# A change to a kernel

A Trainium2 kernel in raw Bass. Each change is traced through the code before it is run; then its result is given, and at the end why.

## The inputs

From the reference program:

~~~python
D_MODEL = 1024
BATCH = 1
SEQ = 256
DEPTH = 1
DEC_BATCH = 1
DEC_SEQ = 256
PAST_LEN = 128
GRID_W = 64
NA_HEADS = 8
NA_HEAD_DIM = 64
NA_WIDTH = NA_HEADS * NA_HEAD_DIM
NA_ROWS = 8
NA_COLS = 16
NA_KEY_COLS = 2 * NA_COLS
SG_WIDTH = 512
SG_GROUPS = 4
SG_GROUP_DIM = SG_WIDTH // SG_GROUPS
SG_CHUNK = 128
CV_WIDTH = 512
CV_KERNEL = 31
IN_WIDTH = 3 * NA_WIDTH + 2 * SG_WIDTH + 2 * CV_WIDTH
SPLIT_POINTS = (NA_WIDTH, 2 * NA_WIDTH, 3 * NA_WIDTH, 3 * NA_WIDTH + SG_WIDTH,
                3 * NA_WIDTH + 2 * SG_WIDTH, 3 * NA_WIDTH + 2 * SG_WIDTH + CV_WIDTH)
N_BRANCH = 3
N_EXPERTS = 16
N_GROUPS = 4
EXPERTS_PER_GROUP = N_EXPERTS // N_GROUPS
TOP_K = 2
EXPERT_FF = 512
ALPHA = (2 * DEPTH) ** 0.25
BETA = (8 * DEPTH) ** -0.25
LN_EPS = 1e-5
NEG_INF = -1e30
kernel_name = "hybrid_na_sgmlp_conv_moe_encoder"
~~~

The reference program's inputs, by name, type and shape:

~~~text
x_prompt: float32 [1, 256, 1024]
x_sample: float32 [1, 256, 1024]
emb_ln_g: float32 [1024]
emb_ln_b: float32 [1024]
w_in: float32 [1, 1024, 3584]
b_in: float32 [1, 3584]
w_gate: float32 [1, 1024, 3072]
b_gate: float32 [1, 3072]
rpb: float32 [1, 8, 15, 31]
w_a_o: float32 [1, 512, 1024]
sg_ln_g: float32 [1, 512]
sg_ln_b: float32 [1, 512]
w_s: float32 [1, 4, 128, 128]
b_s: float32 [1, 4, 128]
w_b_o: float32 [1, 512, 1024]
conv_w: float32 [1, 31, 512]
conv_b: float32 [1, 512]
cv_ln_g: float32 [1, 512]
cv_ln_b: float32 [1, 512]
w_c_o: float32 [1, 512, 1024]
w_o: float32 [1, 1024, 1024]
b_o: float32 [1, 1024]
ln1_g: float32 [1, 1024]
ln1_b: float32 [1, 1024]
w_router: float32 [1024, 16]
b_router: float32 [16]
w_e1: float32 [1, 16, 1024, 512]
w_e3: float32 [1, 16, 1024, 512]
w_e2: float32 [1, 16, 512, 1024]
ln2_g: float32 [1, 1024]
ln2_b: float32 [1, 1024]
~~~

## The kernel

This version passes the check below. Parts that the changes do not touch are left out, as marked.

~~~python
from contextlib import ExitStack
import concourse.bass as bass
from concourse import mybir
P = 128
F32 = mybir.dt.float32
F32R = mybir.dt.float32r
I32 = mybir.dt.int32
ALU = mybir.AluOpType
ACT = mybir.ActivationFunctionType
AX = mybir.AxisListType
D = 1024
DC = D // P
T = 512
TT = T // P
SEQ = 256
W = 512
WC = W // P
# ... lines 18 to 23 left out
SHIFT = (0, -8, -16)
TAPS = 31
HALO = TAPS // 2
EXPERTS = 16
# ... lines 28 to 30 left out
EPS = 1e-5
QSCALE = 64 ** -0.5
RAW = 6
MORE = 6
# ... lines 35 to 39 left out
C_IDENT, C_BEFORE, C_IOTA, C_ONES = 0, 128, 256, 384
C_TOKEN = 512
C_HIGHER = 516
C_MASK = 532
C_ALL = C_MASK + 3 * KCOLS
# ... lines 45 to 51 stand in the diff
    def __init__(self):
        self.used, self.full, self.at = [0] * 8, [0] * 8, {}
    def use(self, name, bank, unit=None):
        self.loop(1, 0, [(name, bank, unit)])
    def loop(self, times, units, uses):
        used, full = list(self.used), list(self.full)
        for name, bank, unit in uses:
            self.at[name] = [bank, used[bank], full[bank], unit, units]
            used[bank] += 1
            full[bank] += unit is None
        for name, bank, _ in uses:
            self.at[name] += [used[bank] - self.used[bank], full[bank] - self.full[bank]]
        self.used = [a + (b - a) * times for a, b in zip(self.used, used)]
        self.full = [a + (b - a) * times for a, b in zip(self.full, full)]
def plan_banks():
# ... lines 67 to 76 left out
    for t in range(TT):
        b.use(("vsg", t), 4 + t, U_VSG + 3)
    for c in range(WC):
        b.use(("q", c), 4 + 2 * (c % 2), U_QK + 2 * c)
        b.use(("k", c), 5 + 2 * (c % 2), U_QK + 2 * c + 1)
    for g in range(8):
        b.use(("scores", g), g % 2)
        b.use(("probsT", g), 2)
        b.use(("attended", g), 3)
# ... lines 86 to 100 stand in the diff
    for t in range(TT):
        for h in range(2):
            b.use(("x1T", t, h), 2 * t + h)
    b.use("router", 0)
    b.use("r_s", 2)
    b.use("position", 1)
    return b
M_H1, M_H3, M_Y, M_XT, M_HT, M_INFO = 0, 1, 2, 4, 6, 7
def encoder_layer(nc, A, out_prompt, out_sample):
# ... lines 110 to 112 left out
    def sem(name):
        return ctx.enter_context(nc.semaphore(name))
    x0_dram = nc.dram_tensor("x0_scratch", (T, D), F32).ap()
    v_dram = nc.dram_tensor("v_scratch", (T, W), F32).ap()
    rpb_dram = nc.dram_tensor("rpb_scratch", (QCOLS, A["rpb"].shape[1] * A["rpb"].shape[2] * A["rpb"].shape[3]),
# ... lines 118 to 120 left out
    def sb(stack, name, shape, dt=F32):
        return stack.enter_context(nc.sbuf_tensor(name, [P] + shape, dt))
# ... lines 123 to 126 left out
    vec = sb(ctx, "vec", [V_ALL])
    conv_col = sb(ctx, "conv_col", [TAPS, WC])
    stats = sb(ctx, "stats", [TT, 2, 6])
    mv = sb(ctx, "mv", [TT, 2])
    rstd = sb(ctx, "rstd", [TT])
    var_eps = sb(ctx, "var_eps", [TT])
    minus_half = sb(ctx, "minus_half", [TT])
# ... lines 134 to 139 left out
    before = const[:, C_BEFORE:C_BEFORE + P]
    iota = const[:, C_IOTA:C_IOTA + P]
    ones = const[:, C_ONES:C_ONES + P]
    token = const[:, C_TOKEN:C_TOKEN + TT]
    mix = ExitStack()
    xT_hi = sb(mix, "xT_hi", [DC, T], F32R)
    xT_lo = sb(mix, "xT_lo", [DC, T], F32R)
    branch_hi = [sb(mix, f"branch{n}_hi", [WC, T], F32R) for n in range(2)]
    branch_lo = [sb(mix, f"branch{n}_lo", [WC, T], F32R) for n in range(2)]
    conv_in = sb(mix, "conv_in", [WC, 2, SEQ + 2 * HALO])
    conv = sb(mix, "conv", [WC, T])
# ... lines 151 to 154 left out
    bias = sb(early, "bias", [WC, 4, P])
    probs = sb(early, "probs", [2, W])
# ... lines 157 to 160 left out
    sg_g = sb(early, "sg_g", [W])
    sg_b = sb(early, "sg_b", [W])
    bv = sb(early, "bv", [W])
    bvs = sb(early, "bvs", [W])
    tmp = sb(early, "tmp", [2, W])
    conv_odd = sb(early, "conv_odd", [W])
    early.close()
    first = ExitStack()
    x_in = sb(first, "x_in", [TT, D])
    rows_v = sb(first, "rows_v", [P])
    rows_c = sb(first, "rows_c", [P])
    w_s = sb(first, "w_s_in", [4, P])
    first.close()
    late = ExitStack()
    mT_hi = sb(late, "mT_hi", [DC, T], F32R)
# ... lines 176 to 185 stand in the diff
    ln1_g = sb(residual, "ln1_g", [D])
    ln1_b = sb(residual, "ln1_b", [D])
    b_o = sb(residual, "b_o", [D])
    emb_g = sb(residual, "emb_g", [D])
    emb_b = sb(residual, "emb_b", [D])
    residual.close()
    moe = ExitStack()
    raw_rows = sb(moe, "raw_rows", [MORE, UNIT])
    ln2_g = sb(moe, "ln2_g", [D])
# ... lines 195 to 249 left out
    unit_used = sem("unit_used")
    psum_full = [sem(f"psum_full{b}") for b in range(8)]
    psum_free = [sem(f"psum_free{b}") for b in range(8)]
    dve_step = sem("dve_step")
    pool_step = sem("pool_step")
    pool_go = sem("pool_go")
    halo_zero = sem("halo_zero")
    var_ready = sem("var_ready")
    rstd_ready = sem("rstd_ready")
    x0_normal = sem("x0_normal")
# ... lines 260 to 267 stand in the diff
    max_ready = sem("max_ready")
    exp_done = sem("exp_done")
    probs_ready = sem("probs_ready")
    attn_hi = sem("attn_hi")
# ... lines 272 to 275 left out
    gated_lo = sem("gated_lo")
    conv_ready = sem("conv_ready")
    centred = sem("centred")
    squared = sem("squared")
    conv_root = sem("conv_root")
    conv_scaled = sem("conv_scaled")
    conv_silu = sem("conv_silu")
    conv_hi = sem("conv_hi")
    conv_lo = sem("conv_lo")
    merged_ready = sem("merged_ready")
    merged_hi = sem("merged_hi")
    merged_lo = sem("merged_lo")
# ... lines 288 to 318 left out
    def bank(name):
        return psum[banks.at[name][0]]
    def filled(name, i=None):
        b, _, full, unit, units, _, more = banks.at[name]
        if unit is None:
            return psum_full[b], nth(full + 1, more, i)
        return unit_used, nth(unit + 1, units, i)
# ... lines 326 to 328 left out
    def drained(name, i=None):
        b, used, _, _, _, more, _ = banks.at[name]
        return psum_free[b], nth(used + 1, more, i)
    def frees(name):
        return psum_free[banks.at[name][0]]
    def fills(name):
        return psum_full[banks.at[name][0]]
# ... lines 336 to 342 left out
    def raw_there(j, per=0, i=None):
# ... lines 344 to 346 left out
        before = U_MOE // RAW if s // MORE == 1 else 0
# ... lines 348 to 351 left out
        at = s % MORE if s // MORE == 1 else RAW + (s if s < MORE else s - RAW)
        return raw_loaded[at], nth(16 * (before + turn + 1), 16 * per // ring, i)
# ... lines 354 to 356 left out
        return psum_free[b], n + m_used[b]
    def m_drained(b, n):
        return psum_free[b], n + (m_used[b] + 1)
    def tokens_of(t):
# ... lines 361 to 371 stand in the diff
        s = j % SPLIT if j < U_MOE else (j - U_MOE) % M_SPLIT
        return w_hi[:, s, :] if s < SPLIT else w_hi_more[:, s - SPLIT, :]
    def lo_slot(j):
        s = j % SPLIT if j < U_MOE else (j - U_MOE) % M_SPLIT
# ... lines 376 to 378 left out
    def attended_out(g, h2, rows):
        return bank(("attended", g))[rows, :].rearrange(
# ... lines 381 to 385 left out
    w_gate = A["w_gate"][0].rearrange("(c p) n -> p c n", p=P)
    w_branch = [A[n][0].rearrange("(c p) n -> p c n", p=P) for n in ("w_a_o", "w_b_o", "w_c_o")]
# ... lines 388 to 397 left out
    def _(sp):
        def load(j, source, n, per=0, i=None):
            if RAW <= j < U_MOE:
                sp.wait_ge(lo_cast, nth(j - RAW + 1, per, i))
            if U_MOE + MORE <= j < U_MOE + 2 * MORE or j >= U_OVER:
                sp.wait_ge(lo_cast, nth(j - RAW - MORE + 1, per, i))
            elif j >= U_MOE + RING:
                sp.wait_ge(lo_cast, nth(j - RING + 1, per, i))
            elif j == U_MOE:
                sp.wait_ge(unit_used, U_WO)
            elif j == U_MOE + 2 * MORE:
                sp.wait_ge(unit_used, U_WO + 4)
            elif j == U_MOE + 3 * MORE:
                for t in range(TT):
                    sp.wait_ge(x1_ready[t], 1)
                    sp.dma_start(x1_dram[tokens_of(t), :], x1[:, t, :]).then_inc(x1_stored, 16)
            sp.dma_start(raw_slot(j).rearrange("p (c n) -> p c n", n=n), source).then_inc(
                raw_there(j)[0], 16)
# ... lines 416 to 418 left out
        copy, heads, table_row = rpb_dram.shape[1], A["rpb"].shape[2] * A["rpb"].shape[3], A["rpb"].shape[3]
        def load_bias(h2, hp, qr):
            for pat, j in ((0, 0), (1, 1), (2, 3)):
                at = (2 * hp + h2) * heads + (7 - qr) * table_row + 15 + SHIFT[pat]
# ... lines 423 to 428 left out
        for u in range(U_MERGE):
# ... lines 430 to 439 left out
            if u == 17:
                for t in range(TT):
                    sp.wait_ge(*drained(("v", t)))
                    sp.dma_start(v_dram[tokens_of(t), :], vs[:, t, :]).then_inc(v_stored, 16)
            if u in (18, 19):
                seq = u - 18
                sp.wait_ge(v_stored, 16 * TT)
                v_grid = v_dram[seq * SEQ:(seq + 1) * SEQ, :].rearrange("(r c) n -> r c n", c=GRID)
                for j in range(4):
                    sp.dma_start(v_win[:, seq, j, :], v_grid[:, WINDOW[j]:WINDOW[j] + KCOLS, :]).then_inc(
                        v_windows, 16)
            if u in in_chunk:
                f = in_chunk[u]
                load(u, w_in[:, :, f * P:(f + 1) * P], P)
# ... lines 454 to 469 stand in the diff
        def load_expert(kind, j, e, per=0, i=None):
            for k in range(4):
                if kind == 2:
# ... lines 473 to 524 left out
    def _(act):
        act.dma_start(const[:], A["consts"]).then_inc(const_loaded, 16)
        for at, n, a in ((V_IN, 28, "b_in"), (V_GATE, 24, "b_gate"), (V_CONVB, 4, "conv_b"),
                         (V_CVG, 4, "cv_ln_g"), (V_CVB, 4, "cv_ln_b")):
            act.dma_start(rows_v[at:at + n, :], A[a][0].rearrange("(r c) -> r c", c=P)).then_inc(rows_loaded, 16)
        for at, a in ((V_EMBG, "emb_ln_g"), (V_EMBB, "emb_ln_b")):
# ... lines 531 to 534 left out
        def cast_hi(j, per=0, i=None):
            act.wait_ge(*raw_there(j, per, i))
            if U_MOE <= j < U_MOE + M_SPLIT:
                act.wait_ge(unit_used, U_MOE)
            elif j >= U_MOE:
                act.wait_ge(unit_used, nth(j - M_SPLIT + 1, per, i))
            elif j >= SPLIT:
                act.wait_ge(unit_used, nth(j - SPLIT + 1, per, i))
            act.copy(hi_slot(j), raw_slot(j)).then_inc(hi_cast, 1)
        for t in range(TT):
            act.wait_ge(rstd_ready, t + 1)
            act.activation(x_in[:, t, :], x_in[:, t, :], ACT.Identity, scale=rstd[:, t:t + 1],
                           bias=mu_rstd[:, t:t + 1]).then_inc(x0_normal, 1)
        cast_hi(0)
        act.wait_ge(*drained("vectors"))
        for c in range(DC + 1):
            if c < DC:
# ... lines 552 to 554 left out
                act.activation(conv[:, c % WC, :], bank(("x0T", c))[:], ACT.Identity, scale=column(V_EMBG + c),
                               bias=column(V_EMBB + c)).then_inc(x0T_full, 1)
# ... lines 557 to 562 left out
        def glu(c):
# ... lines 564 to 566 left out
            act.activation(tmp[:, 0, :], bank(("glu_g", c))[:], ACT.Sigmoid,
                           bias=column(V_IN + 24 + c)).then_inc(frees(("glu_g", c)), 1)
        def keys(c):
            act.wait_ge(*filled(("k", c)))
            act.activation(kT[:, c, :], bank(("k", c))[:], ACT.Identity,
                           bias=column(V_IN + 4 + c)).then_inc(frees(("k", c)), 1)
# ... lines 573 to 587 left out
        def copy_probsT(g):
            act.wait_ge(*filled(("probsT", g)))
            if g:
                act.wait_ge(*filled(("attended", g - 1)))
            act.copy(probsT[:], bank(("probsT", g))[:]).then_inc(frees(("probsT", g)), 1)
        def split_attended(g):
            act.wait_ge(*filled(("attended", g)))
            for h2 in range(2):
# ... lines 596 to 609 stand in the diff
        for u in range(U_MERGE + 1):
            if u < U_MERGE:
                cast_hi(u + 2)
            if 20 <= u < 28:
                copy_probsT(u - 20)
            if 21 <= u < 29:
# ... lines 616 to 636 stand in the diff
            if 18 <= u < 26:
                exp_rows(u - 18)
            if u == U_VSG + 3:
                for t in range(TT):
                    act.wait_ge(*drained(("vsg", t)))
# ... lines 642 to 684 stand in the diff
            act.wait_ge(rstd_ready, 6 + t)
            act.activation(x1[:, t, :], x1[:, t, :], ACT.Identity, scale=rstd[:, t:t + 1],
                           bias=mu_rstd[:, t:t + 1]).then_inc(normalised, 1)
        for t in range(TT):
            for half in range(2):
                name = ("x1T", t, half)
                act.wait_ge(*filled(name))
                act.copy(x1T[:, 4 * half:4 * half + 4, tokens_of(t)],
                         bank(name)[:].rearrange("p (c n) -> p c n", c=4)).then_inc(frees(name), 1)
            cast_hi(U_MOE + t)
        act.wait_ge(*filled("router"))
        act.activation(scoresT[0:EXPERTS, :], bank("router")[0:EXPERTS, :], ACT.Sigmoid).then_inc(frees("router"), 1)
# ... lines 697 to 709 left out
        def scale_y(unit, n, q, half):
            act.wait_ge(unit_used, unit + 1)
            act.wait_ge(rows_ready, n + 1)
            act.activation(y[:, q, half * 512:(half + 1) * 512], psum[M_Y + half][:], ACT.Copy,
                           scale=slot_gate[:, q:q + 1]).then_inc(psum_free[M_Y + half], 1)
# ... lines 715 to 767 left out
        for t in range(TT - 2):
            act.wait_ge(rstd_ready, 10 + t)
            act.activation(x1[:, t, :], x1[:, t, :], ACT.Identity, scale=rstd[:, t:t + 1],
                           bias=mu_rstd[:, t:t + 1]).then_inc(normalised, 1)
    @block.vector
    def _(dve):
        steps = [0, 0, None]
        def step(k=1):
            steps[0] += k
            return steps[0] if steps[2] is None else steps[2] * steps[1] + steps[0]
        def cast_lo(j, per=0, i=None):
            dve.wait_ge(hi_cast, nth(j + 1, per, i))
            dve.tensor_tensor(lo_slot(j), raw_slot(j), hi_slot(j).bitcast(F32),
                              ALU.subtract).then_inc(lo_cast, 1)
# ... lines 782 to 795 left out
        for t in range(TT):
            dve.wait_ge(x_loaded[t], 16)
            row_stats(x_in[:, t, :], t).then_inc(var_ready, 1)
        dve.wait_ge(*filled("vectors"))
        dve.tensor_copy(conv_col[:].rearrange("p t c -> p (t c)"), bank("vectors")[:, V_ALL:V_ALL + TAPS * WC])
        dve.tensor_copy(vec[:], bank("vectors")[:, 0:V_ALL]).then_inc(frees("vectors"), 1)
        cast_lo(0)
        for c in range(DC):
            dve.wait_ge(x0T_hi_done, c + 1)
            dve.tensor_tensor(xT_lo[:, c, :], conv[:, c % WC, :], xT_hi[:, c, :].bitcast(F32),
                              ALU.subtract).then_inc(frees(("x0T", c)), 1)
        cast_lo(1)
        dve.wait_ge(*filled("w_s"))
        dve.wait_ge(x0_stored, 16 * TT)
# ... lines 810 to 816 stand in the diff
                shifted = None if k == TAPS else conv_in[:, c, :, k:k + SEQ]
                even = conv[:, c, :].rearrange("p (s t) -> p s t", s=2)
                odd = conv_odd[:].rearrange("p (s t) -> p s t", s=2)
                if k == 0:
                    dve.wait_ge(*drained(("glu_a", c)))
                    o = dve.tensor_scalar(even, shifted, conv_col[:, k, c:c + 1], column(V_CONVB + c),
                                          ALU.mult, ALU.add)
                elif k == TAPS:
                    dve.wait_ge(dve_step, steps[0])
                    dve.tensor_tensor(even, even, odd, ALU.add).then_inc(conv_ready, 1)
                    continue
                elif k == 1:
                    if c:
                        dve.wait_ge(conv_ready, c)
                    o = dve.tensor_scalar(odd, shifted, conv_col[:, k, c:c + 1], None, ALU.mult)
                else:
                    dve.wait_ge(dve_step, last[k % 2])
                    sum_ = odd if k % 2 else even
                    o = dve.scalar_tensor_tensor(out=sum_, in0=shifted, scalar=conv_col[:, k, c:c + 1], in1=sum_,
                                                 op0=ALU.mult, op1=ALU.add)
                o.then_inc(dve_step, 1)
                last[k % 2] = step()
        def glu(c):
            dve.wait_ge(*filled(("glu_a", c)))
            dve.wait_ge(*drained(("glu_g", c)))
            if c == 0:
                dve.wait_ge(halo_zero, 1)
            dve.scalar_tensor_tensor(
                out=conv_in[:, c, :, HALO:HALO + SEQ], in0=bank(("glu_a", c))[:].rearrange("p (s t) -> p s t", s=2),
                scalar=column(V_IN + 20 + c), in1=tmp[:, 0, :].rearrange("p (s t) -> p s t", s=2),
                op0=ALU.add, op1=ALU.mult).then_inc(frees(("glu_a", c)), 1)
        def mask_scores(g):
# ... lines 849 to 855 stand in the diff
            dve.scalar_tensor_tensor(out=row, in0=bank(("scores", g))[:], scalar=QSCALE,
                                     in1=bias[:, g // 2, :, :].rearrange("p j k -> p (j k)"),
                                     op0=ALU.mult, op1=ALU.add).then_inc(frees(("scores", g)), 1)
            dve.wait_ge(*drained(("scores", g)))
            dve.tensor_reduce(neg_max[:, g % 2, :], row.rearrange("p (j k) -> p j k", j=4), AX.X,
                              ALU.max).then_inc(dve_step, 1)
            dve.wait_ge(dve_step, step())
            dve.tensor_scalar(neg_max[:, g % 2, :], neg_max[:, g % 2, :], -1.0, None, ALU.mult).then_inc(max_ready, 1)
        def divide_probs(g):
            dve.wait_ge(exp_done, g + 1)
            dve.reciprocal(exp_inv[:, g % 2, :], exp_sum[:, g % 2, :]).then_inc(dve_step, 1)
            dve.wait_ge(dve_step, step())
            row = probs[:, g % 2, :].rearrange("p (j k) -> p j k", j=4)
            dve.tensor_tensor(row, row, exp_inv[:, g % 2, :].unsqueeze(2).to_broadcast([P, 4, P]),
                              ALU.mult).then_inc(probs_ready, 1)
        def split_attended(g):
# ... lines 872 to 876 left out
            o.then_inc(frees(("attended", g)), 1)
        def gated_chunk_lo(c):
            dve.wait_ge(gated_hi, c + 1)
            dve.tensor_tensor(branch_lo[1][:, c, :], tmp[:, c % 2, :], branch_hi[1][:, c, :].bitcast(F32),
                              ALU.subtract).then_inc(gated_lo, 1)
        for u in range(U_MERGE + 1):
            if u < U_MERGE:
                cast_lo(u + 2)
            if 19 <= u < 27:
                divide_probs(u - 19)
            if 21 <= u < 29:
# ... lines 888 to 917 stand in the diff
                dve.wait_ge(bias_loaded, 16 * 12 * 8)
                for n, j in enumerate((0, 2, 1, 3)):
                    mask = const[:, C_MASK + KCOLS * PATTERN[j]:C_MASK + KCOLS * (PATTERN[j] + 1)]
                    if j == 1:
                        dve.wait_ge(bias_ready, n)
                    dve.tensor_tensor(bias[:, :, j, :].rearrange("p h (r c) -> p h r c", r=ROWS),
# ... lines 924 to 933 stand in the diff
                dve.wait_ge(early_loaded, 16 * 5)
                for t in range(TT):
                    dve.wait_ge(*filled(("v", t)))
                    dve.tensor_tensor(vs[:, t, :], bank(("v", t))[:], bv[:],
                                      ALU.add).then_inc(frees(("v", t)), 1)
            if u == U_VSG + 3:
                dve.wait_ge(v_stored, 16 * TT)
                for t in range(TT):
                    dve.wait_ge(*filled(("vsg", t)))
                    dve.tensor_tensor(vs[:, t, :], bank(("vsg", t))[:], bvs[:], ALU.add).then_inc(
# ... lines 944 to 948 left out
            if U_VSG + 8 <= u < U_VSG + 12:
                dve.wait_ge(rstd_ready, 5)
                normalise(vs[:, u - U_VSG - 8, :], u - U_VSG - 8, sg_g[:], sg_b[:]).then_inc(vs_ready, 1)
            if U_USG <= u < U_MERGE:
                c = u - U_USG
                dve.wait_ge(*filled(("spatial", c)))
                if c:
                    dve.wait_ge(gated, c)
                dve.tensor_tensor(bv[:].rearrange("p (t n) -> p t n", t=TT),
                                  bank(("spatial", c))[:].rearrange("p (t n) -> p t n", t=TT),
                                  b_s[:, c, :].unsqueeze(1).to_broadcast([P, TT, P]), ALU.add).then_inc(
                    frees(("spatial", c)), 1)
# ... lines 961 to 1005 stand in the diff
            half = x1[:, t, n * 512:(n + 1) * 512]
            dve.tensor_tensor(half, half, bank(name)[:], ALU.add).then_inc(frees(name), 1)
            dve.wait_ge(*drained(name))
            dve.bn_stats(stats[:, t, n, :], half).then_inc(dve_step, 1)
            step()
        def scale_x1(t):
            dve.wait_ge(normalised, t + 1)
            dve.tensor_tensor(x1[:, t, :], x1[:, t, :], ln1_g[:], ALU.mult).then_inc(scaled, 1)
            if t % 2:
                dve.wait_ge(scaled, t + 1)
                dve.tensor_tensor(x1[:, t, :], x1[:, t, :], ln1_b[:], ALU.add).then_inc(x1_ready[t], 1)
# ... lines 1017 to 1185 left out
        with dve.Fori(0, 5) as i:
            base = steps[0]
# ... lines 1188 to 1194 left out
        with dve.register("over_dve") as reg:
            dve.reg_load(reg, overflow[0:1, 0:1])
            with dve.If(dve.snap(reg) > 0):
                with dve.Fori(0, EXPERTS) as e:
                    base = steps[0]
# ... lines 1200 to 1220 left out
        for t in range(TT):
            row = x1[:, t, :]
# ... lines 1223 to 1244 left out
    def _(pool):
# ... lines 1246 to 1250 left out
        def root(n, t):
# ... lines 1252 to 1255 left out
            pool.tensor_scalar(mu_rstd[:, t:t + 1], mv[:, t, 0:1], rstd[:, t:t + 1], -1.0, ALU.mult,
                               ALU.mult).then_inc(rstd_ready, 1)
# ... lines 1258 to 1260 left out
        pool.wait_ge(*filled("w_s"))
        b_in = A["b_in"][0]
        pool.dma_start(bv[:], b_in[2 * W:3 * W].partition_broadcast(P)).then_inc(early_loaded, 16)
        pool.dma_start(bvs[:], b_in[4 * W:5 * W].partition_broadcast(P)).then_inc(early_loaded, 16)
        pool.dma_start(sg_g[:], A["sg_ln_g"][0].partition_broadcast(P)).then_inc(early_loaded, 16)
# ... lines 1266 to 1282 stand in the diff
        pool.dma_start(emb_g[:], A["emb_ln_g"].partition_broadcast(P)).then_inc(residual_loaded, 16)
        pool.wait_ge(unit_used, U_WO)
        pool.dma_start(emb_b[:], A["emb_ln_b"].partition_broadcast(P)).then_inc(residual_loaded, 16)
        pool.wait_ge(unit_used, U_WO + 3)
# ... lines 1287 to 1356 left out
    def _(pe):
        def open_bank(name, i=None):
            if banks.at[name][1]:
                pe.wait_ge(*empty(name, i))
# ... lines 1361 to 1369 left out
        def features(j, outs, x_hi, x_lo, per=0, i=None, chunk_there=None):
            pe.wait_ge(lo_cast, nth(j + 1, per, i))
            hi, lo = unit_of(hi_slot(j), len(outs) * P), unit_of(lo_slot(j), len(outs) * P)
            chunks = UNIT // (len(outs) * P)
            for d, name in enumerate(outs):
                open_bank(name, i)
                cols = slice(d * P, (d + 1) * P)
                for c in range(chunks):
                    if chunk_there is not None:
                        pe.wait_ge(*chunk_there(c))
                    o = three(bank(name)[:], hi[:, c, cols], lo[:, c, cols], x_hi[:, c, :], x_lo[:, c, :],
                              c == 0, c == chunks - 1)
            o.then_inc(unit_used, 1)
# ... lines 1383 to 1427 left out
        for u in range(U_MERGE):
# ... lines 1429 to 1448 left out
            if u >= U_USG:
# ... lines 1450 to 1452 left out
                pe.wait_ge(*drained("w_s"))
# ... lines 1454 to 1456 left out
                o.then_inc(fills(("spatial", c)), 1)
            if 20 <= u < 28:
                if u == 20:
                    pe.wait_ge(v_windows, 16 * 8)
                attend(u - 20)
            if 19 <= u < 27:
# ... lines 1463 to 1497 stand in the diff
            for k in range(1 if n else 4):
                pe.wait_ge(merged_lo, 2 * k + 2)
                tokens(U_WO + 4 * n + k, k, k == 3, [bank(("mixed", n, t))[:] for t in range(TT)], mT_hi, mT_lo,
                       in_row)
        for t in range(TT):
            name = ("mixed", 1, t)
            for k in range(1, 4):
                j = U_WO + 4 + k
# ... lines 1506 to 1537 left out
        for k in range(1, TT + 1):
            at = EXPERTS * k
            o = pe.matmul(bank("position")[:, at:80], ones, sel[:, 0:80 - at], start=False, stop=k == TT)
        o.then_inc(fills("position"), 1)
        def slots(n, e, q):
            pe.wait_ge(onehot_ready, n + 1)
            pe.wait_ge(*m_empty(M_INFO, n))
            for t in range(TT):
                row = info[:, t, e, :] if isinstance(e, int) else info[:, t, bass.ds(e, 1), :].rearrange(
# ... lines 1547 to 1647 left out
def kernel(**inputs):
# ... lines 1649 to 1658 left out
    outs = [nc.dram_tensor(f"out_{i}_dram", (1, SEQ, D), F32, kind="ExternalOutput").ap() for i in range(2)]
# ... lines 1660 to 1662 left out
~~~

## The check

Each version is built for the chip and then run in the instruction-level simulator with its race detector on. The run must end, and the outputs must be finite and agree with the reference within bounds. A version can fail by a data race, a semaphore race, a deadlock, NaN or inf, wrong values, a read of memory that it has not written, or a refusal by the build. The simulator fills memory that was never written with NaN and refuses most reads of bytes that still belong to an earlier tile.

## Change 1, to the kernel above

~~~diff
--- before.py
+++ after.py
@@ -45,7 +45,9 @@
 V_IN, V_GATE, V_CONVB, V_CVG, V_CVB, V_EMBG, V_EMBB, V_ALL = 0, 28, 52, 56, 60, 64, 72, 80
 U_GLU, U_V, U_VSG, U_QK, U_USG = 0, 8, 12, 16, 24
 U_MERGE = 28
-U_WO = U_MERGE + 36
+U_LAST = U_MERGE + 24
+U_WO = U_LAST + 12
+R_MEAN, R_VAR = 2, 3
 U_MOE = U_WO + 8
 U_OVER = U_MOE + 12 * EXPERTS
 class Banks:
@@ -86,15 +88,23 @@
     for c in range(WC):
         b.use(("usg", c), 4 + c % 2, U_USG + c)
         b.use(("spatial", c), 6 + c % 2)
-    b.use("conv_mean", 0)
-    b.use("conv_var", 1)
-    uses = []
-    for r in range(2):
+    for r in range(4):
+        for n in range(2):
+            u = U_MERGE + 6 * r + 3 * n
+            for d in range(2):
+                b.use(("gate", r, n, d), 4 * n + d, u + d)
+            for d in range(2):
+                b.use(("branch", r, n, d), 4 * n + 2 + d, u + 2)
+            if r == R_MEAN and n == 0:
+                b.use("conv_mean", 2)
+            if r == R_VAR and n == 0:
+                b.use("conv_var", 3)
+    for r in range(4):
+        u = U_LAST + 3 * r
         for d in range(2):
-            uses += [(("gate", r, d, n), 3 * d + n, U_MERGE + 9 * r + 3 * d + n) for n in range(3)]
-        for n, bank in enumerate((6, 0, 2)):
-            uses += [(("branch", r, d, n), bank + d, U_MERGE + 9 * r + 6 + n) for d in range(2)]
-    b.loop(2, 18, uses)
+            b.use(("gate", r, 2, d), 4 * (r % 2) + d, u + d)
+        for d in range(2):
+            b.use(("branch", r, 2, d), 4 * (r % 2) + 2 + d, u + 2)
     for n in range(2):
         for t in range(TT):
             b.use(("mixed", n, t), 4 * n + t, U_WO + 4 * n + 3 if n == 0 or t == TT - 1 else None)
@@ -176,10 +186,14 @@
     mT_lo = sb(late, "mT_lo", [DC, T], F32R)
     branch_hi.append(sb(late, "branch2_hi", [WC, T], F32R))
     branch_lo.append(sb(late, "branch2_lo", [WC, T], F32R))
-    gate = sb(late, "gate", [2, 3, T])
+    gate = sb(late, "gate", [2, 2, T])
     part = sb(late, "part", [2, T])
-    merged = sb(late, "merged", [2, T])
+    conv_ln = sb(late, "conv_ln", [3, T])
     late.close()
+    lower = ExitStack()
+    mT_hi_too = sb(lower, "mT_hi_span", [DC, T], F32R)
+    merged = sb(lower, "merged", [DC, T])
+    lower.close()
     mix.close()
     x1 = sb(ctx, "x1", [TT, D])
     residual = ExitStack()
@@ -260,8 +274,6 @@
     x0T_full = sem("x0T_full")
     x0_stored = sem("x0_stored")
     x0T_hi_done = sem("x0T_hi_done")
-    product_ready = sem("product_ready")
-    pool_conv = sem("pool_conv")
     v_stored = sem("v_stored")
     v_windows = sem("v_windows")
     bias_ready = sem("bias_ready")
@@ -361,11 +373,9 @@
         return slice(t * P, (t + 1) * P)
     def grid(row, seq, col, cols):
         return row[:, seq * SEQ:(seq + 1) * SEQ].rearrange("p (r c) -> p r c", c=GRID)[:, :, col:col + cols]
-    products = {WC - 1: probs, WC - 2: tmp}
-    def added(c, k):
-        return k if c == WC - 1 else TAPS - 1 + k
-    squares = (bvs[:], sg_g[:], sg_b[:], conv_odd[:])
-    conv_vare, conv_rstd, conv_newton = bvs[:], sg_g[:], sg_b[:]
+    halo_flat = conv_in[:].rearrange("p c s t -> p (c s t)")
+    squares = [halo_flat[:, c * T:(c + 1) * T] for c in range(WC)]
+    conv_vare, conv_rstd, conv_newton = conv_ln[:, 0, :], conv_ln[:, 1, :], conv_ln[:, 2, :]
     def column(at):
         return vec[:, at:at + 1]
     def hi_slot(j):
@@ -454,16 +464,16 @@
             else:
                 k, col = (u - U_V, 1024) if u < U_VSG else (u - U_VSG, 2048)
                 load(u, w_in[:, 2 * k:2 * k + 2, col:col + W], W)
-        with sp.Fori(0, 2) as i:
-            for r in range(2):
-                u = U_MERGE + 9 * r
-                for d in range(2):
-                    for n in range(3):
-                        load(u, w_gate[:, :, bass.ds(i * 512 + (n * D + (2 * r + d) * P), P)], P, 18, i)
-                        u += 1
-                for n in range(3):
-                    load(u, w_branch[n][:, :, bass.ds(i * 512 + 2 * r * P, 2 * P)], 2 * P, 18, i)
-                    u += 1
+        def load_gates(u, r, n):
+            for d in range(2):
+                at = n * D + (2 * r + d) * P
+                load(u + d, w_gate[:, :, at:at + P], P)
+            load(u + 2, w_branch[n][:, :, 2 * r * P:2 * (r + 1) * P], 2 * P)
+        for r in range(4):
+            for n in range(2):
+                load_gates(U_MERGE + 6 * r + 3 * n, r, n)
+        for r in range(4):
+            load_gates(U_LAST + 3 * r, r, 2)
         for n in range(2):
             for k in range(4):
                 load(U_WO + 4 * n + k, w_o[:, 2 * k:2 * k + 2, n * 512:(n + 1) * 512], 512)
@@ -596,14 +606,6 @@
                 rows = slice(64 * h2, 64 * h2 + 64)
                 o = act.copy(attended_in(branch_hi[0], g, rows), attended_out(g, h2, rows))
             o.then_inc(attn_hi, 1)
-        def product(c, k):
-            if k == 0:
-                act.wait_ge(*drained(("glu_a", c)))
-            if k >= 3:
-                act.wait_ge(pool_conv, added(c, k - 2))
-            out = (products[c][:, k % 2, :] if k else conv[:, c, :]).rearrange("p (s t) -> p s t", s=2)
-            act.activation(out, conv_in[:, c, :, k:k + SEQ], ACT.Identity, scale=conv_col[:, k, c:c + 1],
-                           bias=column(V_CONVB + c) if k == 0 else 0.0).then_inc(product_ready, 1)
         def gated_chunk_hi(c):
             act.wait_ge(gated, c + 1)
             act.copy(branch_hi[1][:, c, :], tmp[:, c % 2, :]).then_inc(gated_hi, 1)
@@ -616,21 +618,8 @@
                 split_attended(u - 21)
             if u > U_USG:
                 gated_chunk_hi(u - U_USG - 1)
-            if u == 25:
-                for c in range(WC):
-                    act.wait_ge(centred, c + 1)
-                    act.activation(squares[c], conv[:, c, :], ACT.Square).then_inc(squared, 1)
-            if u == 26:
-                act.wait_ge(*drained("conv_var"))
-                act.activation(conv_rstd, conv_vare, ACT.Sqrt).then_inc(conv_root, 1)
             if u < U_V and u % 2:
                 glu(u // 2)
-            if 8 <= u < 16:
-                for k in range(4 * (u - 8), min(TAPS, 4 * (u - 7))):
-                    product(WC - 1, k)
-            if 16 <= u < 24:
-                for k in range(4 * (u - 16), min(TAPS, 4 * (u - 15))):
-                    product(WC - 2, k)
             if U_QK <= u < U_USG:
                 c = (u - U_QK) // 2
                 keys(c) if u % 2 else queries(c)
@@ -642,43 +631,59 @@
                     act.activation(vs[:, t, :], vs[:, t, :], ACT.Gelu_apprx_tanh).then_inc(vsg_gelu, 1)
             if U_USG <= u < U_MERGE:
                 c = u - U_USG
-                if c == 0:
-                    act.wait_ge(pool_conv, added(WC - 2, TAPS - 1))
                 if c >= 2:
                     act.wait_ge(gated_lo, c - 1)
                 act.wait_ge(*filled(("usg", c)))
                 act.activation(tmp[:, c % 2, :], bank(("usg", c))[:], ACT.Gelu_apprx_tanh,
                                bias=column(V_IN + 12 + c)).then_inc(frees(("usg", c)), 1)
-        for c in range(WC):
-            act.wait_ge(conv_scaled, c + 1)
-            act.activation(conv[:, c, :], conv[:, c, :], ACT.Silu, bias=column(V_CVB + c),
-                           scale=column(V_CVG + c)).then_inc(conv_silu, 1)
-        for c in range(WC):
-            act.wait_ge(conv_silu, c + 1)
-            act.copy(branch_hi[2][:, c, :], conv[:, c, :]).then_inc(conv_hi, 1)
-        with act.Fori(0, 2) as i:
-            for r in range(2):
-                u = U_MERGE + 9 * r
-                for d in range(2):
-                    for n in range(3):
-                        cast_hi(u + 2, 18, i)
-                        name = ("gate", r, d, n)
-                        if r:
-                            act.wait_ge(*drained(("branch", r - 1, d, n), i))
-                        else:
-                            act.wait_ge(*drained(("branch", 1, d, n), i - 1))
-                        act.wait_ge(*filled(name, i))
-                        act.activation(gate[:, d, n, :], bank(name)[:], ACT.Sigmoid,
-                                       bias=vec[:, bass.ds(i * 4 + (V_GATE + n * DC + 2 * r + d), 1)]).then_inc(
-                            frees(name), 1)
-                        u += 1
-                for n in range(3):
-                    cast_hi(u + 2, 18, i)
-                    u += 1
-                for d in range(2):
-                    act.wait_ge(merged_ready, i * 4 + (2 * r + d + 1))
-                    act.copy(mT_hi[:, bass.ds(i * 4 + (2 * r + d), 1), :].rearrange("p o n -> p (o n)"),
-                             merged[:, d, :]).then_inc(merged_hi, 1)
+        def open_gate(r, n, d):
+            if n < 2 and r:
+                act.wait_ge(*drained(("branch", r - 1, n, d)))
+            elif n == 2 and r < 2:
+                act.wait_ge(*drained(("branch", 3, r, d)))
+            elif n == 2:
+                act.wait_ge(*drained(("branch", r - 2, 2, d)))
+            name = ("gate", r, n, d)
+            act.wait_ge(*filled(name))
+            act.activation(gate[:, n if n < 2 else r % 2, d, :], bank(name)[:], ACT.Sigmoid,
+                           bias=column(V_GATE + n * DC + 2 * r + d)).then_inc(frees(name), 1)
+        def merged_hi_rows(r):
+            for c in (2 * r, 2 * r + 1):
+                act.wait_ge(merged_ready, c + 1)
+                act.copy(mT_hi[:, c, :], merged[:, c, :]).then_inc(merged_hi, 1)
+        for r in range(4):
+            for n in range(2):
+                u = U_MERGE + 6 * r + 3 * n
+                cast_hi(u + 2) if u > U_MERGE else None
+                open_gate(r, n, 0)
+                cast_hi(u + 3)
+                open_gate(r, n, 1)
+                cast_hi(u + 4)
+                if r == R_MEAN and n == 1:
+                    for c in range(WC):
+                        act.wait_ge(centred, c + 1)
+                        act.activation(squares[c], conv[:, c, :], ACT.Square).then_inc(squared, 1)
+                if r == R_VAR and n == 1:
+                    act.wait_ge(*drained("conv_var"))
+                    act.activation(conv_rstd, conv_vare, ACT.Sqrt).then_inc(conv_root, 1)
+        for r in range(4):
+            u = U_LAST + 3 * r
+            cast_hi(u + 2)
+            open_gate(r, 2, 0)
+            if r == 0:
+                for c in range(WC):
+                    act.wait_ge(conv_scaled, c + 1)
+                    act.activation(conv[:, c, :], conv[:, c, :], ACT.Silu, bias=column(V_CVB + c),
+                                   scale=column(V_CVG + c)).then_inc(conv_silu, 1)
+                for c in range(WC):
+                    act.wait_ge(conv_silu, c + 1)
+                    act.copy(branch_hi[2][:, c, :], conv[:, c, :]).then_inc(conv_hi, 1)
+            else:
+                merged_hi_rows(r - 1)
+            cast_hi(u + 3)
+            open_gate(r, 2, 1)
+            cast_hi(u + 4)
+        merged_hi_rows(3)
         for u in range(U_WO + 2, U_MOE):
             cast_hi(u)
         for t in range(TT):
@@ -810,7 +815,7 @@
         dve.tensor_copy(w_sT[:].rearrange("p g t -> p (g t)"), bank("w_s")[:]).then_inc(frees("w_s"), 1)
         dve.wait_ge(*drained("vectors"))
         last = {0: 0, 1: 0}
-        conv_steps = (WC - 2) * (TAPS + 1)
+        conv_steps = WC * (TAPS + 1)
         def convolve(start, end):
             for n in range(start, min(end, conv_steps)):
                 c, k = divmod(n, TAPS + 1)
@@ -849,7 +854,6 @@
             dve.wait_ge(*filled(("scores", g)))
             if g == 0:
                 dve.wait_ge(bias_ready, 4)
-                dve.wait_ge(pool_conv, TAPS - 1)
             if g >= 2:
                 dve.wait_ge(*filled(("probsT", g - 2)))
             row = probs[:, g % 2, :]
@@ -888,30 +892,6 @@
                 split_attended(u - 21)
             if u > U_USG:
                 gated_chunk_lo(u - U_USG - 1)
-            if u == 25:
-                dve.wait_ge(*filled("conv_mean"))
-                for c in range(WC):
-                    dve.scalar_tensor_tensor(out=conv[:, c, :], in0=bank("conv_mean")[:], scalar=-1.0 / W,
-                                             in1=conv[:, c, :], op0=ALU.mult, op1=ALU.add).then_inc(centred, 1)
-                dve.wait_ge(centred, WC)
-                dve.sem_inc(frees("conv_mean"), 1)
-            if u == 26:
-                dve.wait_ge(*filled("conv_var"))
-                dve.tensor_scalar(conv_vare, bank("conv_var")[:], 1.0 / W, EPS, ALU.mult, ALU.add).then_inc(
-                    frees("conv_var"), 1)
-                dve.wait_ge(conv_root, 1)
-                dve.reciprocal(conv_rstd, conv_rstd).then_inc(dve_step, 1)
-                dve.wait_ge(dve_step, step())
-                dve.scalar_tensor_tensor(out=conv_newton, in0=conv_rstd, scalar=-0.5, in1=conv_rstd, op0=ALU.mult,
-                                         op1=ALU.mult).then_inc(dve_step, 1)
-                dve.wait_ge(dve_step, step())
-                dve.tensor_tensor(conv_newton, conv_newton, conv_vare, ALU.mult).then_inc(dve_step, 1)
-                dve.wait_ge(dve_step, step())
-                dve.scalar_tensor_tensor(out=conv_rstd, in0=conv_newton, scalar=1.5, in1=conv_rstd, op0=ALU.add,
-                                         op1=ALU.mult).then_inc(dve_step, 1)
-                dve.wait_ge(dve_step, step())
-                for c in range(WC):
-                    dve.tensor_tensor(conv[:, c, :], conv[:, c, :], conv_rstd, ALU.mult).then_inc(conv_scaled, 1)
             if u < U_V and u % 2:
                 glu(u // 2)
             if u == 17:
@@ -924,10 +904,8 @@
                                       bias[:, :, 1 if j == 2 else j, :].rearrange("p h (r c) -> p h r c", r=ROWS),
                                       mask.unsqueeze(1).unsqueeze(1).to_broadcast([P, WC, ROWS, KCOLS]),
                                       ALU.add).then_inc(bias_ready, 1)
-            if u < U_V:
-                convolve(5 * (u - 1) if u else 0, 5 * u)
-            elif u < 16:
-                convolve(35 + 4 * (u - 8), 35 + 4 * (u - 7))
+            if 1 <= u <= 16:
+                convolve(5 * (u - 1), 5 * u)
             if 18 <= u < 26:
                 mask_scores(u - 18)
             if u == U_V + 3:
@@ -961,45 +939,92 @@
                 dve.wait_ge(*drained(("spatial", c)))
                 dve.wait_ge(*drained(("usg", c)))
                 dve.tensor_tensor(tmp[:, c % 2, :], bv[:], tmp[:, c % 2, :], ALU.mult).then_inc(gated, 1)
-        for c in range(WC):
-            dve.wait_ge(conv_hi, c + 1)
-            dve.tensor_tensor(branch_lo[2][:, c, :], conv[:, c, :], branch_hi[2][:, c, :].bitcast(F32),
-                              ALU.subtract).then_inc(conv_lo, 1)
-        with dve.Fori(0, 2) as i:
-            base = steps[0]
-            steps[1:] = 4, i
-            for r in range(2):
-                u = U_MERGE + 9 * r
-                for k in range(9):
-                    cast_lo(u + k + 2, 18, i)
-                    if k < 6:
-                        continue
-                    n = k - 6
-                    if n == 2:
-                        dve.wait_ge(dve_step, step(0))
-                    for d in range(2):
-                        name = ("branch", r, d, n)
-                        dve.wait_ge(*filled(name, i))
-                        dve.wait_ge(*drained(("gate", r, d, n), i))
-                        out = merged[:, d, :] if n == 0 else part[:, d, :]
-                        dve.tensor_tensor(out, gate[:, d, n, :], bank(name)[:], ALU.mult).then_inc(frees(name), 1)
-                    for d in range(2):
-                        dve.wait_ge(*drained(("branch", r, d, n), i))
-                        if n == 1:
-                            dve.tensor_tensor(merged[:, d, :], merged[:, d, :], part[:, d, :], ALU.add).then_inc(
-                                dve_step, 1)
-                            step()
-                        if n == 2:
-                            dve.tensor_tensor(merged[:, d, :], merged[:, d, :], part[:, d, :], ALU.add).then_inc(
-                                merged_ready, 1)
-                for d in range(2):
-                    dve.wait_ge(merged_hi, i * 4 + (2 * r + d + 1))
-                    chunk = bass.ds(i * 4 + (2 * r + d), 1)
-                    dve.tensor_tensor(mT_lo[:, chunk, :].rearrange("p o n -> p (o n)"), merged[:, d, :],
-                                      mT_hi[:, chunk, :].rearrange("p o n -> p (o n)").bitcast(F32),
-                                      ALU.subtract).then_inc(merged_lo, 1)
-            assert steps[0] - base == 4
-        steps[:] = base + 8, 0, None
+        def centre():
+            dve.wait_ge(*filled("conv_mean"))
+            for c in range(WC):
+                dve.scalar_tensor_tensor(out=conv[:, c, :], in0=bank("conv_mean")[:], scalar=-1.0 / W,
+                                         in1=conv[:, c, :], op0=ALU.mult, op1=ALU.add).then_inc(centred, 1)
+            dve.wait_ge(centred, WC)
+            dve.sem_inc(frees("conv_mean"), 1)
+        def variance():
+            dve.wait_ge(*filled("conv_var"))
+            dve.tensor_scalar(conv_vare, bank("conv_var")[:], 1.0 / W, EPS, ALU.mult, ALU.add).then_inc(
+                frees("conv_var"), 1)
+        def scale_conv():
+            dve.wait_ge(conv_root, 1)
+            dve.reciprocal(conv_rstd, conv_rstd).then_inc(dve_step, 1)
+            dve.wait_ge(dve_step, step())
+            dve.scalar_tensor_tensor(out=conv_newton, in0=conv_rstd, scalar=-0.5, in1=conv_rstd, op0=ALU.mult,
+                                     op1=ALU.mult).then_inc(dve_step, 1)
+            dve.wait_ge(dve_step, step())
+            dve.tensor_tensor(conv_newton, conv_newton, conv_vare, ALU.mult).then_inc(dve_step, 1)
+            dve.wait_ge(dve_step, step())
+            dve.scalar_tensor_tensor(out=conv_rstd, in0=conv_newton, scalar=1.5, in1=conv_rstd, op0=ALU.add,
+                                     op1=ALU.mult).then_inc(dve_step, 1)
+            dve.wait_ge(dve_step, step())
+            for c in range(WC):
+                dve.tensor_tensor(conv[:, c, :], conv[:, c, :], conv_rstd, ALU.mult).then_inc(conv_scaled, 1)
+        def weigh(r, n):
+            for d in range(2):
+                name = ("branch", r, n, d)
+                dve.wait_ge(*filled(name))
+                dve.wait_ge(*drained(("gate", r, n, d)))
+                out = part[:, d, :] if n else merged[:, 2 * r + d, :]
+                dve.tensor_tensor(out, gate[:, n if n < 2 else r % 2, d, :], bank(name)[:], ALU.mult).then_inc(
+                    frees(name), 1)
+            for d in range(2 if n else 0):
+                row = merged[:, 2 * r + d, :]
+                dve.wait_ge(*drained(("branch", r, 0, d)))
+                dve.wait_ge(*drained(("branch", r, n, d)))
+                o = dve.tensor_tensor(row, row, part[:, d, :], ALU.add)
+                if n == 1:
+                    o.then_inc(dve_step, 1)
+                    step()
+                else:
+                    o.then_inc(merged_ready, 1)
+        def merged_lo_rows(r):
+            for c in (2 * r, 2 * r + 1):
+                dve.wait_ge(merged_hi, c + 1)
+                dve.tensor_tensor(mT_lo[:, c, :], merged[:, c, :], mT_hi[:, c, :].bitcast(F32),
+                                  ALU.subtract).then_inc(merged_lo, 1)
+        done = 80
+        for r in range(4):
+            for n in range(2):
+                u = U_MERGE + 6 * r + 3 * n
+                if u > U_MERGE:
+                    cast_lo(u + 2)
+                    convolve(done, done + 4)
+                    done += 4
+                if r == R_MEAN and n == 1:
+                    centre()
+                cast_lo(u + 3)
+                convolve(done, done + 4)
+                done += 4
+                if r == R_VAR and n == 1:
+                    variance()
+                cast_lo(u + 4)
+                if n:
+                    dve.wait_ge(dve_step, step(0))
+                weigh(r, n)
+                convolve(done, done + 4)
+                done += 4
+                if r == R_VAR and n == 1:
+                    scale_conv()
+        for r in range(4):
+            u = U_LAST + 3 * r
+            cast_lo(u + 2)
+            if r == 0:
+                for c in range(WC):
+                    dve.wait_ge(conv_hi, c + 1)
+                    dve.tensor_tensor(branch_lo[2][:, c, :], conv[:, c, :], branch_hi[2][:, c, :].bitcast(F32),
+                                      ALU.subtract).then_inc(conv_lo, 1)
+                dve.wait_ge(dve_step, step(0))
+            cast_lo(u + 3)
+            if r:
+                merged_lo_rows(r - 1)
+            cast_lo(u + 4)
+            weigh(r, 2)
+        merged_lo_rows(3)
         def add_mixed(n, t):
             name = ("mixed", n, t)
             dve.wait_ge(*filled(name))
@@ -1266,17 +1291,9 @@
         pool.dma_start(sg_b[:], A["sg_ln_b"][0].partition_broadcast(P)).then_inc(early_loaded, 16)
         pool.dma_start(b_s[:].rearrange("p g t -> p (g t)"),
                        A["b_s"][0].rearrange("g t -> (g t)").partition_broadcast(P)).then_inc(early_loaded, 16)
-        for c in (WC - 1, WC - 2):
-            for k in range(1, TAPS):
-                if c == WC - 2 and k == 14:
-                    pool.wait_ge(var_ready, 2 * TT)
-                    pool.tensor_tensor(rstd[:], var_eps[:], minus_half[:], ALU.pow).then_inc(rstd_ready, 1)
-                pool.wait_ge(product_ready, (WC - 1 - c) * TAPS + k + 1)
-                if k > 1:
-                    pool.wait_ge(pool_conv, added(c, k - 1))
-                pool.tensor_tensor(conv[:, c, :], conv[:, c, :], products[c][:, k % 2, :], ALU.add).then_inc(
-                    pool_conv, 1)
-        pool.wait_ge(unit_used, U_WO - 3)
+        pool.wait_ge(var_ready, 2 * TT)
+        pool.tensor_tensor(rstd[:], var_eps[:], minus_half[:], ALU.pow).then_inc(rstd_ready, 1)
+        pool.wait_ge(unit_used, U_WO - 1)
         for t in range(TT):
             pool.dma_start(x1[:, t, :], x0_dram[tokens_of(t), :]).then_inc(x0_reloaded, 16)
         pool.dma_start(b_o[:], A["b_o"][0].partition_broadcast(P)).then_inc(residual_loaded, 16)
@@ -1463,35 +1480,37 @@
                 g = u - 19
                 pe.wait_ge(probs_ready, g + 1)
                 turn(("probsT", g), lambda k: probs[:, g % 2, k * P:(k + 1) * P])
-            if u == 24:
-                pe.wait_ge(conv_ready, WC - 2)
-                pe.wait_ge(pool_conv, added(WC - 2, TAPS - 1))
-                open_bank("conv_mean")
-                for c in range(WC):
-                    o = pe.matmul(bank("conv_mean")[:], ones, conv[:, c, :], start=c == 0, stop=c == WC - 1)
-                o.then_inc(fills("conv_mean"), 1)
-            if u == 25:
-                open_bank("conv_var")
-                for c in range(WC):
-                    pe.wait_ge(squared, c + 1)
-                    o = pe.matmul(bank("conv_var")[:], ones, squares[c], start=c == 0, stop=c == WC - 1)
-                o.then_inc(fills("conv_var"), 1)
-        with pe.Fori(0, 2) as i:
-            for r in range(2):
-                u = U_MERGE + 9 * r
-                for d in range(2):
-                    for n in range(3):
-                        features(u, [("gate", r, d, n)], xT_hi, xT_lo, 18, i)
-                        u += 1
-                for n in range(3):
-                    if n == 0:
-                        pe.wait_ge(*drained(("attended", 7)))
-                    elif n == 1:
-                        pe.wait_ge(gated_lo, WC)
-                    else:
-                        pe.wait_ge(conv_lo, WC)
-                    features(u, [("branch", r, d, n) for d in range(2)], branch_hi[n], branch_lo[n], 18, i)
-                    u += 1
+        def conv_mean():
+            pe.wait_ge(conv_ready, WC)
+            open_bank("conv_mean")
+            for c in range(WC):
+                o = pe.matmul(bank("conv_mean")[:], ones, conv[:, c, :], start=c == 0, stop=c == WC - 1)
+            o.then_inc(fills("conv_mean"), 1)
+        def conv_var():
+            open_bank("conv_var")
+            for c in range(WC):
+                pe.wait_ge(squared, c + 1)
+                o = pe.matmul(bank("conv_var")[:], ones, squares[c], start=c == 0, stop=c == WC - 1)
+            o.then_inc(fills("conv_var"), 1)
+        def merge(u, r, n):
+            for d in range(2):
+                features(u + d, [("gate", r, n, d)], xT_hi, xT_lo)
+            if n == 0:
+                pe.wait_ge(*drained(("attended", 7)))
+            elif n == 1:
+                pe.wait_ge(gated_lo, WC)
+            else:
+                pe.wait_ge(conv_lo, WC)
+            features(u + 2, [("branch", r, n, d) for d in range(2)], branch_hi[n], branch_lo[n])
+        for r in range(4):
+            merge(U_MERGE + 6 * r, r, 0)
+            if r == R_MEAN:
+                conv_mean()
+            if r == R_VAR:
+                conv_var()
+            merge(U_MERGE + 6 * r + 3, r, 1)
+        for r in range(4):
+            merge(U_LAST + 3 * r, r, 2)
         for n in range(2):
             for t in range(TT):
                 open_bank(("mixed", n, t))
~~~

### Trace

1. Hunks in order.
- Constants: `U_LAST = U_MERGE + 24` = 52, `U_WO` = 64 as before, `R_MEAN, R_VAR = 2, 3`.
- Bank plan: gates on 4n+d, branches on 4n+2+d, `conv_mean` on bank 2, `conv_var` on bank 3, then the n=2 group on 4(r%2)+….
- Buffers: `gate` shrinks to [2,2,T]; `conv_ln` is new; `merged` becomes [DC,T] in a new `lower` stack over the `late` addresses.
- Semaphores `product_ready` and `pool_conv` go.
- `squares` move into `conv_in`; the layer-norm rows move to `conv_ln`.
- SP: the merge loads are unrolled in a new order.
- ACT: `product` is removed; the merge loop is rewritten with `cast_hi(u + 2..4)`.
- DVE: all four conv chunks go through `convolve`; the merge loop is rewritten with `cast_lo(u + 2..4)`.
- Pool: products removed, `unit_used` wait raised to U_WO-1.
- PE: mean and variance move into the merge loop.

2. Bank plan against PE order. PE runs merge(r,0), then `conv_mean` at r=2 or `conv_var` at r=3, then merge(r,1), matching the order of `b.use`. On bank 2 the sequence branch(2,0,0), conv_mean, branch(3,0,0) frees once each: `weigh`, `dve.sem_inc(frees("conv_mean"), 1)`, `weigh`. On bank 3, branch(3,0,1) then conv_var, freed by `weigh` and `variance`. No count is off.

3. `merged` over `mT_lo`. Within `lower`, `mT_hi_span` takes 16 KiB from where `mT_hi` starts, so `merged[:, c, :]` lies on the bytes of `mT_lo[:, c, :]`. Does the low write destroy something still needed? `merged_lo_rows` waits `merged_hi` ≥ c+1, so ACT has read the row; the subtract then reads and writes the same addresses element by element. The Trainium skill gives `tensor_tensor` no 2-port mode, so no split-half overlap arises. This closes.

4. `squares` in `conv_in`. 4·512 = 2048 floats fit in 4·2·286 = 2288. ACT writes them after `centred`; `centre` waits for `conv_mean`, which waits `conv_ready` ≥ 4, and each last add waits `dve_step` for every tap. All reads of `conv_in` are over.

5. Conv count: 4·32 = 128 steps. The main loop gives 80; the merge groups add 8, 12, 12, 12 (124), and the first call in group r=2, n=0 finishes 128. `centre` comes in r=2, n=1. This order holds. `conv_odd` is the last early tile; the left-out sizes prevent a full address sum, so nothing is claimed there.

6. Cast sequence on ACT. The unchanged main loop is `for u in range(U_MERGE + 1): if u < U_MERGE: cast_hi(u + 2)`, whose last cast is at u=27: unit 29. The old merge loop began with `cast_hi(u + 2, 18, i)` at u=28: unit 30. The new one has `cast_hi(u + 2) if u > U_MERGE else None`. At r=0, n=0, u=28, unit 30 is skipped, then `cast_hi(31)` and `cast_hi(32)` follow. The next group, u=31, casts 33, 34, 35. Middle group u=40: 42, 43, 44. Last of the first loop, u=49: 51, 52, 53. Second loop: u=52 gives 54..56, u=61 gives 63..65. Is unit 30 cast elsewhere? `cast_hi(U_WO + 2)` onward starts at 66. No printed call covers 30.

7. DVE has the same gap: main loop to `cast_lo(29)`, then `if u > U_MERGE: cast_lo(u + 2)`, so 31 is next. After index m ≥ 31 is cast, `hi_cast` and `lo_cast` equal m, not m+1.

8. Effect at unit 30. PE calls `features(30, …)` for branch(0,0) with `pe.wait_ge(lo_cast, 31)`. `cast_lo(31)` waits `hi_cast` ≥ 32, met once ACT has cast 32, and makes `lo_cast` 31. PE then multiplies by whatever older weights lie in unit 30's slot: finite, but wrong.

9. Raw ring. `load(30)` fills raw slot 0, and no cast now waits for its own count before `load(36)`, which only waits `lo_cast` ≥ 31. Two DMAs write the same slot, and the Trainium skill on DMA says two DMAs through one engine are not ordered in completion. A detector may report this as a data race; whether it treats one issuing queue as ordered is not shown.

10. Does the shifted count stall? `cast_lo(j)` waits `hi_cast` ≥ j+1, now requiring `cast_hi(j+1)`. Middle: at u=40, `cast_lo(42)` needs `cast_hi(43)`, behind `open_gate(2,0,0)`; that needs PE unit 40 with `lo_cast` ≥ 41, supplied by `cast_lo(41)`, which needs only `cast_hi(42)`. It progresses, provided the slot waits allow it (SPLIT is left out). At r=3, n=1, ACT waits for `conv_var` after `cast_hi(53)`; `variance` sits behind `cast_lo(52)`, which needs 53. It progresses.

11. Last group, r=3, u=61. ACT: `cast_hi(63)`, gate, `merged_hi_rows(2)`, `cast_hi(64)`, gate, `cast_hi(65)`. Total hi casts: 66 indices minus one = 65. ACT then enters `merged_hi_rows(3)` and waits `merged_ready` ≥ 7. DVE in that group: `cast_lo(65)` waits `hi_cast` ≥ 66, and only after it comes `weigh(3, 2)`, which gives `merged_ready` 7 and 8. Count 66 needs `cast_hi(66)`, which ACT issues after `merged_hi_rows(3)`. Each engine waits for the other; no other engine increments either semaphore in the printed lines. This is a cycle on every schedule.

12. Pool: `unit_used` ≥ 63 is reachable only if PE passes unit 62 (`lo_cast` ≥ 63), which `cast_lo(63)` supplies. Unit 64 needs `lo_cast` ≥ 65, which never comes. This is consistent with step 11.

13. Weighing. The skipped unit 30 gives stale weights (never compared, since the run does not end), a possible unordered rewrite of raw slot 0, and a certain mutual wait between ACT and DVE at the end of the merge. The certain fault is the hang; the DMA rewrite is the main rival, as it would come earlier if reported. The forecast is a deadlock.

Verdict before the run: it deadlocks (chance of passing: 3 in 100).

### Result

The version deadlocked.

~~~text
DeadlockException: Deadlock detected!
simulate(): machine quiescent with 43 timeline(s) still parked — deadlock:
  core 0 I-1306: parked on SemWait { wait: SyncWait { sync_type: semaphore, id: 182, ant_name: Some("merged_ready"), wait_mode: sem_ge_imm, wait_value: Some(7), wait_reg: None }, receive_overhead_ns: 8 }
  core 0 I-2745: parked on SemWait { wait: SyncWait { sync_type: semaphore, id: 133, ant_name: Some("hi_cast"), wait_mode: sem_ge_imm, wait_value: Some(66), wait_reg: None }, receive_overhead_ns: 7 }
  core 0 I-317: parked on SemWait { wait: SyncWait { sync_type: semaphore, id: 134, ant_name: Some("lo_cast"), wait_mode: sem_ge_imm, wait_value: Some(65), wait_reg: None }, receive_overhead_ns: 0 }
  core 0 I-3818: parked on SemWait { wait: SyncWait { sync_type: semaphore, id: 135, ant_name: Some("unit_used"), wait_mode: sem_ge_imm, wait_value: Some(67), wait_reg: None }, receive_overhead_ns: 8 }
  core 0 I-6041: parked on SemWait { wait: SyncWait { sync_type: semaphore, id: 134, ant_name: Some("lo_cast"), wait_mode: sem_ge_imm, wait_value: Some(65), wait_reg: None }, receive_overhead_ns: 29 }
[cut]
~~~

## Trying a fix

Step 6 names the skipped unit 30 and step 11 the cycle: the parked waits `merged_ready` 7, `hi_cast` 66 and `lo_cast` 65 are its counts. The message is cut. Both merge loops must cast unit 30, as step 7 finds the same gap in the low casts.

~~~diff
--- before.py
+++ after.py
@@ -655,5 +655,5 @@
             for n in range(2):
                 u = U_MERGE + 6 * r + 3 * n
-                cast_hi(u + 2) if u > U_MERGE else None
+                cast_hi(u + 2)
                 open_gate(r, n, 0)
                 cast_hi(u + 3)
@@ -992,6 +992,6 @@
             for n in range(2):
                 u = U_MERGE + 6 * r + 3 * n
+                cast_lo(u + 2)
                 if u > U_MERGE:
-                    cast_lo(u + 2)
                     convolve(done, done + 4)
                     done += 4
~~~

Each unit from 0 to 65 is then cast once, so `cast_hi(65)` brings `hi_cast` to 66 before ACT waits for `merged_ready`, and `weigh(3, 2)` can follow. The convolution still takes 8 steps in the first group and ends at 128 before `centre`. The remaining risk is a fault that the hang hid, likely an overlap of `conv_ln` or `part` with early tiles of left-out sizes; the printed counts otherwise close. Chance of passing: 85 in 100.

The patched version passed the check.

The run confirms that the two skipped casts caused the hang; the patched version was not run on a chip. The patch cures the fault: it adds only the missing work and gives up no part of the change. Neither hunk was tested alone. Two details need correcting: `lo_cast` 65 is step 12's count, not step 11's, and "before ACT waits for `merged_ready`" holds for 7 and 8, as ACT waits for 1 to 6 earlier.

## Why change 1 failed

The rule comes from the code: `cast_hi` and `cast_lo` each add one per unit, and their readers wait for the unit's index plus one, so every index must be cast. Before the change, the merge loop opened with an unconditional `cast_hi(u + 2, 18, i)` and the matching low cast, which covered the first unit after the main loop. A chip would hang too: the Trainium skill on debugging hangs lists unsatisfiable semaphore waits as a cause.

The trace in hindsight. The forecast was right. Steps 6, 7 and 11 decided it, and they hold.

Step 10 left the slot waits open because SPLIT is not printed; the parked values show that the run got to the last group, and the patched version ran to its end. Step 8, stale weights for unit 30, follows from the code; step 9, a race of the two DMAs into raw slot 0, is not shown by it, although one queue does not by itself order a write after an earlier write. The run confirms neither: the printed part of the message shows no race, and no output of the failing version was compared. The patched version has neither: its `load(36)` waits for `lo_cast` 31, which there means that `cast_lo(30)` is done, and so the earlier DMA has landed.

To carry over. When a loop is rewritten around look-ahead calls such as `cast_hi(u + 2)`, list every unit index cast across the boundary with the previous loop. If one is skipped, carry the short counter through every later wait, up to the last, and see what must run before the next increment.
